# Low-part split of three gate-weight chunks of the last branch moved from VectorE to a ScalarE negation plus an accumulating GpSimd DMA

A Trainium2 kernel in raw Bass, reviewed for correctness before it was run.

## The reference

~~~python
import math
import jax, jax.numpy as jnp
from jax import lax
import numpy as np
D_MODEL = 1024
BATCH = 1
SEQ = 512
DEPTH = 1
N_BRANCH = 4
MIX_WIDTH = D_MODEL // N_BRANCH
EPS = 1e-6
Q_BLOCK = 128
A_HEAD_DIM = 64
A_HEADS = MIX_WIDTH // A_HEAD_DIM
IDX_HEADS = 8
IDX_DIM = 32
TOPK_MAX = 256
POOL_WINDOWS = (2, 4, 8, 16)
POOL_GROUPS = len(POOL_WINDOWS)
POOL_GROUP_DIM = MIX_WIDTH // POOL_GROUPS
GMLP_CHUNK = 128
GMLP_GROUPS = 4
GMLP_GROUP_DIM = MIX_WIDTH // GMLP_GROUPS
SB_HEAD_DIM = 64
SB_HEADS = MIX_WIDTH // SB_HEAD_DIM
D_FF = ((8 * D_MODEL + 3 * 256 - 1) // (3 * 256)) * 256
SPLIT_SIZES = (
    MIX_WIDTH, MIX_WIDTH, MIX_WIDTH,
    IDX_HEADS * IDX_DIM,
    IDX_DIM,
    IDX_HEADS,
    MIX_WIDTH,
    MIX_WIDTH, MIX_WIDTH,
    MIX_WIDTH, MIX_WIDTH, MIX_WIDTH,
    N_BRANCH * D_MODEL,
)
D_IN = sum(SPLIT_SIZES)
kernel_name = "hybrid_gated_dsa_pool_gmlp_stickbreak"
def _split_points():
    return [int(c) for c in np.cumsum(np.array(SPLIT_SIZES))[:-1]]
def rms_norm(x, g):
    xf = x.astype(jnp.float32)
    y = xf * lax.rsqrt(jnp.mean(xf * xf, axis=-1, keepdims=True) + EPS)
    return (y * g.astype(jnp.float32)).astype(x.dtype)
def layer_norm(x, g):
    xf = x.astype(jnp.float32)
    mu = jnp.mean(xf, axis=-1, keepdims=True)
    xc = xf - mu
    y = xc * lax.rsqrt(jnp.mean(xc * xc, axis=-1, keepdims=True) + EPS)
    return (y * g.astype(jnp.float32)).astype(x.dtype)
def sparse_indexed_attention(q, k, v, q_idx, k_idx, w_idx, q_norm, k_norm):
    B, S, H, Dh = q.shape
    topk = min(TOPK_MAX, S // 4)
    q = rms_norm(q, q_norm)
    k = rms_norm(k, k_norm)
    scale = Dh ** -0.5
    n_blocks = S // Q_BLOCK
    s_pos = jnp.arange(S)
    k_idx_f = k_idx.astype(jnp.float32)
    def block(i):
        start = i * Q_BLOCK
        qb = lax.dynamic_slice_in_dim(q, start, Q_BLOCK, axis=1)
        qib = lax.dynamic_slice_in_dim(q_idx, start, Q_BLOCK, axis=1).astype(jnp.float32)
        wb = lax.dynamic_slice_in_dim(w_idx, start, Q_BLOCK, axis=1).astype(jnp.float32)
        t_pos = start + jnp.arange(Q_BLOCK)
        head_scores = jax.nn.relu(jnp.einsum('bthd,bsd->bths', qib, k_idx_f))
        idx_score = jnp.einsum('bth,bths->bts', wb, head_scores)
        causal = s_pos[None, :] <= t_pos[:, None]
        idx_score = jnp.where(causal[None], idx_score, -jnp.inf)
        _, sel = lax.top_k(idx_score, topk)
        valid = sel <= t_pos[None, :, None]
        k_sel = jax.vmap(lambda kk, ii: kk[ii])(k, sel)
        v_sel = jax.vmap(lambda vv, ii: vv[ii])(v, sel)
        logits = jnp.einsum('bthd,btkhd->bhtk', qb, k_sel).astype(jnp.float32) * scale
        logits = jnp.where(valid[:, None], logits, -jnp.inf)
        p = jax.nn.softmax(logits, axis=-1).astype(v.dtype)
        return jnp.einsum('bhtk,btkhd->bthd', p, v_sel)
    out = lax.map(block, jnp.arange(n_blocks))
    return out.transpose(1, 0, 2, 3, 4).reshape(B, S, H * Dh)
def multiscale_pool(p, w_grp, scale):
    B, S, _ = p.shape
    pg = p.reshape(B, S, POOL_GROUPS, POOL_GROUP_DIM).astype(jnp.float32)
    csum = jnp.pad(jnp.cumsum(pg, axis=1), ((0, 0), (1, 0), (0, 0), (0, 0)))
    pos = jnp.arange(S)
    means = []
    for g, w in enumerate(POOL_WINDOWS):
        lo_idx = jnp.maximum(pos + 1 - w, 0)
        cnt = jnp.minimum(pos + 1, w).astype(jnp.float32)
        means.append((csum[:, 1:, g] - csum[:, lo_idx, g]) / cnt[None, :, None])
    pooled = jnp.stack(means, axis=2) - pg
    y = jnp.einsum('bsgc,gcd->bsgd', pooled, w_grp.astype(jnp.float32))
    return (y.reshape(B, S, MIX_WIDTH) * scale.astype(jnp.float32)).astype(p.dtype)
def chunked_spatial_gating(u, v, ln_g, w_s, b_s):
    B, S, _ = v.shape
    v = layer_norm(v, ln_g)
    vg = v.reshape(B, S // GMLP_CHUNK, GMLP_CHUNK, GMLP_GROUPS, GMLP_GROUP_DIM)
    mask = jnp.tril(jnp.ones((GMLP_CHUNK, GMLP_CHUNK), dtype=w_s.dtype))
    mixed = jnp.einsum('gts,bnsgd->bntgd', w_s * mask[None], vg)
    mixed = mixed + b_s.T[None, None, :, :, None]
    return u * mixed.reshape(B, S, MIX_WIDTH)
def stick_breaking_attention(q, k, v):
    B, S, H, Dh = q.shape
    scale = Dh ** -0.5
    n_blocks = S // Q_BLOCK
    s_pos = jnp.arange(S)
    def block(i):
        start = i * Q_BLOCK
        qb = lax.dynamic_slice_in_dim(q, start, Q_BLOCK, axis=1)
        t_pos = start + jnp.arange(Q_BLOCK)
        z = jnp.einsum('bthd,bshd->bhts', qb, k).astype(jnp.float32) * scale
        strict = (s_pos[None, :] < t_pos[:, None])[None, None]
        log_1m = jnp.where(strict, jax.nn.log_sigmoid(-z), 0.0)
        tail = lax.cumsum(log_1m, axis=3, reverse=True) - log_1m
        a = jnp.where(strict, jnp.exp(jax.nn.log_sigmoid(z) + tail), 0.0)
        return jnp.einsum('bhts,bshd->bthd', a.astype(v.dtype), v)
    out = lax.map(block, jnp.arange(n_blocks))
    return out.transpose(1, 0, 2, 3, 4).reshape(B, S, H * Dh)
def hybrid_mixer(h, w_in, q_norm, k_norm, pool_w, pool_scale,
                 gm_norm, gm_ws, gm_b, w_branch, w_out):
    B, S, _ = h.shape
    z = h @ w_in
    (aq, ak, av, iq, ik, iw, pin, gu, gv, sq, sk, sv, gl) = jnp.split(z, _split_points(), axis=-1)
    o_a = sparse_indexed_attention(
        aq.reshape(B, S, A_HEADS, A_HEAD_DIM), ak.reshape(B, S, A_HEADS, A_HEAD_DIM),
        av.reshape(B, S, A_HEADS, A_HEAD_DIM), iq.reshape(B, S, IDX_HEADS, IDX_DIM),
        ik, iw, q_norm, k_norm)
    o_b = multiscale_pool(pin, pool_w, pool_scale)
    o_c = chunked_spatial_gating(jax.nn.gelu(gu), jax.nn.gelu(gv), gm_norm, gm_ws, gm_b)
    o_d = stick_breaking_attention(
        sq.reshape(B, S, SB_HEADS, SB_HEAD_DIM), sk.reshape(B, S, SB_HEADS, SB_HEAD_DIM),
        sv.reshape(B, S, SB_HEADS, SB_HEAD_DIM))
    o = jnp.stack([o_a, o_b, o_c, o_d], axis=2)
    proj = jnp.einsum('bsnw,nwd->bsnd', o, w_branch)
    gate = jax.nn.sigmoid(gl.astype(jnp.float32)).reshape(B, S, N_BRANCH, D_MODEL)
    merged = jnp.sum(gate.astype(proj.dtype) * proj, axis=2)
    return merged @ w_out
def swiglu_ffn(h, w_gate, w_up, w_down):
    return (jax.nn.silu(h @ w_gate) * (h @ w_up)) @ w_down
def setup_inputs(seed: int = 0) -> dict:
    key = jax.random.key(seed)
    ks = jax.random.split(key, 17)
    f32 = jnp.float32
    def nrm(k, shape, s):
        return jax.random.normal(k, shape, f32) * s
    return {
        "x": nrm(ks[0], (BATCH, SEQ, D_MODEL), 1.0),
        "mix_norm": 1.0 + nrm(ks[1], (DEPTH, D_MODEL), 0.05),
        "w_in": nrm(ks[2], (DEPTH, D_MODEL, D_IN), D_MODEL ** -0.5),
        "attn_q_norm": 1.0 + nrm(ks[3], (DEPTH, A_HEAD_DIM), 0.05),
        "attn_k_norm": 1.0 + nrm(ks[4], (DEPTH, A_HEAD_DIM), 0.05),
        "pool_w": nrm(ks[5], (DEPTH, POOL_GROUPS, POOL_GROUP_DIM, POOL_GROUP_DIM), POOL_GROUP_DIM ** -0.5),
        "pool_scale": 1.0 + nrm(ks[6], (DEPTH, MIX_WIDTH), 0.05),
        "gmlp_norm": 1.0 + nrm(ks[7], (DEPTH, MIX_WIDTH), 0.05),
        "gmlp_w_s": nrm(ks[8], (DEPTH, GMLP_GROUPS, GMLP_CHUNK, GMLP_CHUNK), GMLP_CHUNK ** -0.5),
        "gmlp_b": 1.0 + nrm(ks[9], (DEPTH, GMLP_GROUPS, GMLP_CHUNK), 0.1),
        "w_branch": nrm(ks[10], (DEPTH, N_BRANCH, MIX_WIDTH, D_MODEL), MIX_WIDTH ** -0.5),
        "w_out": nrm(ks[11], (DEPTH, D_MODEL, D_MODEL), D_MODEL ** -0.5),
        "ffn_norm": 1.0 + nrm(ks[12], (DEPTH, D_MODEL), 0.05),
        "w_ffn_gate": nrm(ks[13], (DEPTH, D_MODEL, D_FF), D_MODEL ** -0.5),
        "w_ffn_up": nrm(ks[14], (DEPTH, D_MODEL, D_FF), D_MODEL ** -0.5),
        "w_ffn_down": nrm(ks[15], (DEPTH, D_FF, D_MODEL), D_FF ** -0.5),
    }
def reference(x, mix_norm, w_in, attn_q_norm, attn_k_norm, pool_w, pool_scale,
              gmlp_norm, gmlp_w_s, gmlp_b, w_branch, w_out, ffn_norm,
              w_ffn_gate, w_ffn_up, w_ffn_down):
    for l in range(DEPTH):
        h = rms_norm(x, mix_norm[l])
        x = x + hybrid_mixer(h, w_in[l], attn_q_norm[l], attn_k_norm[l], pool_w[l],
                             pool_scale[l], gmlp_norm[l], gmlp_w_s[l], gmlp_b[l],
                             w_branch[l], w_out[l])
        h = rms_norm(x, ffn_norm[l])
        x = x + swiglu_ffn(h, w_ffn_gate[l], w_ffn_up[l], w_ffn_down[l])
    return x
_drawn_inputs = setup_inputs
def setup_inputs(seed=0):
    import zlib
    import numpy as np
    out = dict(_drawn_inputs(seed))
    spreads = {}
    factors = {'attn_q_norm': 8.0,
     'attn_k_norm': 8.0,
     'gmlp_norm': 5.109,
     'pool_scale': 3.996,
     'gmlp_b': 2.821,
     'ffn_norm': 3.755}
    for name, (base, spread) in spreads.items():
        noise = np.random.default_rng([zlib.crc32(name.encode()), seed]).standard_normal(out[name].shape)
        drawn = base * np.exp(spread * noise) if base else spread * noise
        out[name] = __import__('jax').numpy.asarray(drawn.astype(out[name].dtype))
    for name, factor in factors.items():
        out[name] = (out[name] * factor).astype(out[name].dtype)
    return out
~~~

## The kernel before

This version passed the check below.

Parts that the change does not touch are left out, as marked.

~~~python
import itertools
from contextlib import ExitStack
import concourse.bass as bass
from concourse import mybir
ALU = mybir.AluOpType
ACT = mybir.ActivationFunctionType
AX = mybir.AxisListType
F32 = mybir.dt.float32
F32R = mybir.dt.float32r
P = 128
EPS = 1e-6
TOPK = 128
POOL_WINDOWS = (2, 4, 8, 16)
PAD = POOL_WINDOWS[-1]
HEADS = 4
HEAD_DIM = 64
IDX_HEADS = 8
IDX_DIM = 32
OUTSIDE = -3.0e38
TAKEN = -3.4e38
BETWEEN = -3.2e38
MASKED = -1.0e30
def hybrid_layer(nc, x, mix_norm, w_in, attn_q_norm, attn_k_norm, pool_w, pool_scale, gmlp_norm,
                 gmlp_w_s, gmlp_b, w_branch, w_out, ffn_norm, w_ffn_gate, w_ffn_up, w_ffn_down, out):
    _, SEQ, D = x.shape
    N_BRANCH, MIX = w_branch.shape[1:3]
    D_FF = w_ffn_gate.shape[2]
    TT = SEQ // P
    KT = D // P
    MT = MIX // P
    CW = 256
    CT = CW // P
    CHUNK = KT * CW
    HALF = D // 2
    KC = CHUNK // HALF
    SCALE = float(HEAD_DIM) ** -0.5
# ... lines 37 to 44 left out
    IK = P // 2
# ... lines 46 to 52 left out
    BRANCHES = (2, 1, 3, 0)
    O_SET = (0, 1, 2, 0)
    for m, n in enumerate(BRANCHES):
        proj = ("proj", w_branch[0, n].rearrange("(k p) d -> p k d", p=P), MT, D, m)
        if m > 0:
            chunks.append(proj)
        for q in range(D // CW):
            chunks.append(("rows", in_cols(w_in, col["gl"] + n * D + q * CW), KT, CW, ("gate", m, q)))
        if m == 0:
            chunks.append(proj)
    def acc_chunks(w, k0, nk, group):
        for half in range(2):
            sizes = [min(KC, nk - k) for k in range(0, nk, KC)]
            if half and nk % KC:
                sizes[-2:] = reversed(sizes[-2:])
            for k, kn in zip(itertools.accumulate(sizes, initial=0), sizes):
                src = w[0, (k0 + k) * P:(k0 + k + kn) * P, half * HALF:(half + 1) * HALF]
                chunks.append(("acc", src.rearrange("(k p) d -> p k d", p=P), kn, HALF,
                               (group + half, k, k == 0, k + kn == nk)))
    acc_chunks(w_out, 0, KT, 0)
    MIXER_CHUNKS = len(chunks)
    PROJ_AT = [c for c in range(MIXER_CHUNKS) if chunks[c][0] == "proj"]
    PAIRS = [D_FF // CW // 2, (D_FF // CW + 1) // 2]
    FF_PART = CT * PAIRS[0]
    HIDDEN = CT * max(PAIRS)
    part_at, down_at = [], []
    for part, pairs in enumerate(PAIRS):
        part_at.append(len(chunks))
        for i in range(pairs):
            for w in (w_ffn_gate, w_ffn_up):
                chunks.append(("ffn", in_cols(w, (part * PAIRS[0] + i) * CW), KT, CW, None))
        down_at.append(len(chunks))
        if part == 0:
            chunks.extend([("down", None, KC, HALF, None)] * 9)
    QT = KC
    assert PAIRS[0] * CT == 2 * QT + CT and PAIRS[1] * CT == 3 * QT and QT * HALF == CHUNK
    DOWN = len(chunks)
    def down_block(stage, k0, half, n=QT):
        r0 = (stage * FF_PART + k0) * P
        return w_ffn_down[0, r0:r0 + n * P, half * HALF:(half + 1) * HALF].rearrange("(k p) d -> p k d", p=P)
    FIRST_DOWN = down_at[0]
# ... lines 94 to 98 left out
    DOWN_SRC = {DB11: down_block(1, 0, 0), DB21: down_block(1, QT, 0), DPL: down_block(1, 2 * QT, 0),
# ... lines 100 to 102 left out
    NC = len(chunks)
    DOWN_UNITS = (((F11, "A11", (6, 7), True), (FLEFT, "plain1", (2, 3), False), (F21, "A12", (2, 3), False),
# ... lines 105 to 111 left out
    UNITS = len(DOWN_UNITS[0])
    def unit_tile(stage, n, t):
        return 2 * UNITS * stage + 2 * n + t + 1
    LAST_UNIT = {c: max((stage, n) for stage in range(2) for n, u in enumerate(DOWN_UNITS[stage]) if u[0] == c)
                 for first in (FIRST_DOWN, DOWN) for c in range(first, first + 9)}
    PART_LO = tuple({name: n + 1 for n, name in enumerate(order.split())}
                    for order in ("A12 A11 S2 S3 S1 A22 S4", "A11 A12 S2 S3 S1 A22 S4"))
    X_SUMS = 12
    X_BASE = (2 * TT, 2 * TT + X_SUMS)
    def raw_count(c):
        return c // 2 + 1 - (4 if c > FIRST_DOWN else 0)
    PLAIN = [MIXER_CHUNKS, MIXER_CHUNKS + 1]
    for c in PLAIN:
        chunks[c] = ("plain",) + chunks[c][1:]
    WINO = [c for c in range(NC) if chunks[c][0] == "ffn"]
# ... lines 127 to 132 left out
    QUAD = KT // 2 * P
    W_COLS = 14 * QUAD
    A11, A12, A22, S3, S2, S1, S4 = range(7)
    AQ, AK, AVAL, GVAL = 2, 3, 4, 5
    assert [chunks[c][4] for c in (AQ, AK, AVAL, GVAL)] == ["aq", "ak", "av", "gv"]
    PAIR_AT = {AQ: 2, AK: 0, AVAL: 1, GVAL: 2}
    PAIR_END = {AQ: AK, AVAL: GVAL}
    SUMS_OFF, UP_OFF = 80, 80
    HIGH_OFF = 96
    def hi_pad(c):
        return HIGH_OFF if chunks[c][0] == "ffn" or c == PLAIN[0] else 0
    def w_at(c):
        if c in PAIR_AT:
            return PAIR_AT[c] * CHUNK
# ... lines 147 to 166 left out
    with ExitStack() as ctx:
# ... lines 168 to 176 left out
        def sem(name):
            return ctx.enter_context(nc.semaphore(name))
        KB = 1024
        VECS = KT + 2 * MT + 2
        NORMS = 2 * TT * HEADS + TT
# ... lines 182 to 188 left out
        LINE = 512
        top[0] += LINE // 4
        W_PHASE = top[0] % LINE
        F_PHASE = (W_PHASE + 4 * HIGH_OFF - LINE // 8) % LINE
# ... lines 193 to 218 left out
        PW = PAD + SEQ
# ... lines 220 to 234 left out
        TWO = top[0]
# ... lines 236 to 238 left out
        T_START = in_phase(top[0] + 4 * (W_COLS + HIGH_OFF), F_PHASE)
# ... lines 240 to 242 left out
        AV = top[0]
# ... lines 244 to 262 left out
        KEPT = SEQ * 5 // 2 + 4
        STICK = SEQ * 5 // 2
# ... lines 265 to 309 left out
        MIXN, PSC, GMN, QN, KN = 0, KT, KT + MT, KT + 2 * MT, KT + 2 * MT + 1
        bank = [ctx.enter_context(nc.psum_tensor(f"bank{i}", [P, 512], F32)) for i in range(8)]
# ... lines 312 to 318 left out
        A_BLOCK = {"A11": (slice(0, QT), T1ST), "A21": (slice(0, QT), T2ND), "A12": (slice(QT, 2 * QT), T1ST),
                   "A22": (slice(QT, 2 * QT), T2ND)}
        PLAIN_TILES = (slice(2 * QT, 2 * QT + CT), slice(2 * QT, 3 * QT))
        S_PLACE = {"S1": 2, "S2": 1, "S4": 0, "S3": 3}
# ... lines 323 to 352 left out
                return raw[:, (F11 if c != FT1 else F11 + 1) % 2, :]
            whole = {FT2: f22, FT4: f21, F21: f21, DT3: b12, DT1: b11, DT4: b21, DB22: b22}
            return whole[c][:, :] if c in whole else raw[:, c % 2, :]
        def first_weights(second):
            ks = slice(KT // 2 * second, KT // 2 * (second + 1))
            both = w_hi[:, 0:KT * P].rearrange("p (k c) -> p k c", c=P)[:, ks]
            return both[:, :, 0:IK], both[:, :, IK:P], raw[:, 0, 0:KT * IK].rearrange("p (k c) -> p k c", c=IK)[:, ks]
        def hidden_tile(pair, j):
            return CT * (pair - (PAIRS[0] if pair >= PAIRS[0] else 0)) + j
        def raw_quad(c, j, kk):
            return raw[:, c % 2, :].rearrange("p (kk k j c) -> p kk k j c", kk=2, k=KT // 2, j=CT)[:, kk, :, j, :]
        def quad(w, c, s, n=1):
            at = w_at(c) + s * QUAD + (hi_pad(c) if w is w_hi else 0)
            return w[:, at:at + n * QUAD]
        def pair_of(c):
            part = int(c >= part_at[1])
            i = c - part_at[part]
            return part * PAIRS[0] + i // 2, i % 2
        names = """raw0 raw1 hi_ready lo_ready acc_chunks filled taken0 taken1
            x0 x1s x2 x3 vec_in ws_in gb_in pw_in gain_in x_back const_made corr_made tril_made
            squares_summed var_ready root_ready dve_step pool_step act_step
            rstd_ready h_scaled h_last_scaled h_turned h_hi_ready h_lo_ready vec_turned ws_ready ws_turned
            iw_turned iw_ready mix_in second_hi second_lo ik_moved ik_hi_ready ik_lo_ready first_lo iq_hi_ready iq_stacked iq_lo_stacked idx_filled relu_ready relu_used
            q_hi_ready k_hi_ready stacks_ready rows_zeroed
            qk_scaled qk_turned qk_evac
            v_normed mix_filled mixed_ready windows_summed pooled_ready pool_hi_ready pool_lo_ready pool_filled
            o_hi_ready o_lo_ready sv_hi_ready ones_made sb_filled kept_ready kept_masked beta_ready beta_masked left_ready broken sb_turned
            x1_squared first_hi weight_hi_ready weight_lo_ready sb_out sb_second_ready sb_summed
            bias_ready logits_filled biased_ready prob_summed prob_ready prob_turned
            probT_ready attn_out gated proj_added mg_hi_ready mg_lo_ready
            acc_filled x1_taken h2_scaled h2_turned h2_hi_ready h2_lo_ready h2_copied
            t_made t_hi_ready t_lo_ready sum_made quad_hi_ready quad_lo_ready product_done
            c11_seeded seventh_copied c21_seeded c12_seeded c22_ready gate_taken up_taken
            parked f22_in f21_in f12_in f22_again left_in f_right_in x01_in x23_in
            b11_in b12_in b21_in b22_in right_in s_made s_hi_ready part_lo_ready b_sum_made down_tile down_seeded
            a_hi_ready a_lo_ready stored last_taken last_stored""".split()
        S = {n: sem(n) for n in names}
# ... lines 390 to 394 left out
        O_DONE = (2, 4, 8, 10)
        SB_QUERIES = {3: (0, 0, 512, 0), 2: (1, 0, 384, 513), 0: (1, 384, 128, 898), 1: (2, 0, 256, 1027)}
        SB_KEYS = ((0, 0), (1, 0), (2, 0), (1, 384))
        SB_COL = (0, 512, 1024, 896)
        SB_AT = {3: 0, 2: 512, 0: 896, 1: 1024}
        SB_PARTS = ((0, 512), (512, 1024), (1024, 1280))
        SB_SUB = ((3,), (2, 0), (1,))
        def head_rows(h):
            return (slice(0, 64), slice(64, 128))[::1 if h % 2 == 0 else -1]
        LAST_TILE = 1
        X_STORED = ((1, 0, 0), (2, 1, 0), (7, 2, 1), (8, 3, 1), (9, 2, 0), (10, 3, 0), (11, 0, 1), (None, 1, 1))
        LAST = (slice(HALF, HALF + HALF // 2), slice(HALF + HALF // 2, D))
        D_SLOT, A_SLOT = 10, 16
        SHARED_PROJ, SHARED_TILES = PROJ_AT[2], 3
        assert (SHARED_PROJ - 1 - A_SLOT) % 2 == 0 and SHARED_PROJ - 1 < A_SLOT + 2 * TT
        IDX_SLOT = 2
        IK_ROWS = IDX_DIM + IDX_HEADS
        def split_early(c):
            return IDX_SLOT <= c - 2 < IDX_SLOT + 4
        def wait_taken(eng, f):
# ... lines 415 to 418 left out
        def wait_used(eng, c, beside=False):
            kind, _, _, _, what = chunks[c]
            if kind == "ffn":
                eng.wait_ge(S["product_done"], 7 * (wino_index[c] + 1) - (1 if beside else 0))
            elif kind == "down":
                eng.wait_ge(S["down_tile"], unit_tile(*LAST_UNIT[c], 1))
            elif kind != "acc":
                eng.wait_ge(filled, fill_at[c + 1])
            elif what[3]:
                eng.wait_ge(S["acc_filled"], TT * (what[0] + 1))
            else:
                eng.wait_ge(S["acc_chunks"], sum(k[0] == "acc" and not k[4][3] for k in chunks[:c + 1]))
        @block.sync
        def _(sp):
            def load_x(t):
                sp.dma_start(x_sb[:, t, :], x[0, t * P:(t + 1) * P, :]).then_inc(x_ready[t], 16)
            def load(c):
                _, src, nk, cols, _ = chunks[c]
                if c in (part_at[1], part_at[1] + 1):
                    sp.wait_ge(lo_ready, (FT1, F22)[c - part_at[1]] + 1)
                elif c >= 2:
                    sp.wait_ge(lo_ready, c - 1)
                dst = raw[:, c % 2, 0:nk * cols].rearrange("p (k c) -> p k c", c=cols)
                sp.dma_start(dst, src).then_inc(raw_ready[c % 2], 16)
            load_x(0)
            load_x(1)
            sp.wait_ge(x_ready[0], 16)
            load(0)
            load(1)
            load_x(2)
            load_x(3)
            for c in range(2, MIXER_CHUNKS):
                if c == 4:
                    sp.wait_ge(S["iq_hi_ready"], MT)
                    for block_ in (0, 2):
                        for q in range(4):
                            sp.dma_start(iq_stack[32 * block_:32 * block_ + 32, q::4, :].bitcast(F32),
                                         iq_hi[32 * q:32 * q + 32, :, :].bitcast(F32)).then_inc(S["iq_stacked"], 16)
                load(c)
# ... lines 458 to 476 left out
            load_block(f21[:, :], 0, QT, 0, "f21_in")
            sp.wait_ge(lo_ready, F11)
            load_block(raw[:, (F11 + 1) % 2, :], 0, 0, 1, "f12_in")
            wait_used(sp, before_at(FLEFT))
            load_block(weights_of(FLEFT), 0, 2 * QT, 0, "left_in", CT)
            sp.wait_ge(lo_ready, FT2 + 1)
            sp.wait_ge(S["b_sum_made"], 4)
            sp.dma_start(x_sb[:, 0:2, :], tokens[:, 0:2, :]).then_inc(S["x01_in"], 16)
            sp.wait_ge(lo_ready, FT3 + 1)
            load_block(raw[:, F11 % 2, :], 0, QT, 1, "f22_again")
            sp.wait_ge(lo_ready, FT4 + 1)
            sp.dma_start(x_sb[:, 2:4, :], tokens[:, 2:4, :]).then_inc(S["x23_in"], 16)
            load(part_at[1])
            wait_used(sp, before_at(FRIGHT))
            load_block(weights_of(FRIGHT), 0, 2 * QT, 1, "f_right_in", CT)
            for c in range(part_at[1] + 1, DPL):
                load(c)
            sp.wait_ge(S["product_done"], 7 * (len(WINO) - 1) + 1)
            load_block(b11[:, :], 1, 0, 0, "b11_in")
            load_block(b12[:, :], 1, 0, 1, "b12_in")
            load(DPL)
            sp.wait_ge(S["product_done"], 7 * len(WINO))
            load_block(b22[:, :], 1, QT, 1, "b22_in")
            load_block(b21[:, :], 1, QT, 0, "b21_in")
            sp.wait_ge(lo_ready, DPL + 1)
            sp.dma_start(raw[:, DPR % 2, :].rearrange("p (k c) -> p k c", c=HALF), DOWN_SRC[DPR])\
                .then_inc(S["right_in"], 16)
# ... lines 504 to 513 left out
        def _(pool):
# ... lines 515 to 579 left out
            for h in range(HEADS):
                for n, (_, _, w, at) in enumerate(SB_QUERIES.values()):
                    pool.wait_ge(S["kept_ready"], TT * h + n + 1)
                    masked(kept[:, at + w - P:at + w], 1.0).then_inc(S["kept_masked"], 1)
                for n, (i, (_, _, w, _)) in enumerate(SB_QUERIES.items()):
                    pool.wait_ge(S["beta_ready"], 3 * h + (1, 2, 2, 3)[n])
                    masked(beta[:, SB_AT[i] + w - P:SB_AT[i] + w], 0.0).then_inc(S["beta_masked"], 1)
                for n, (i, (_, _, w, at)) in enumerate(SB_QUERIES.items()):
                    pool.wait_ge(S["left_ready"], TT * h + n + 1)
                    pool.wait_ge(S["beta_masked"], TT * h + n + 1)
                    v = beta[:, SB_AT[i]:SB_AT[i] + w]
                    pool.tensor_tensor(v, v, kept[:, at + 1:at + w + 1], ALU.mult).then_inc(S["broken"], 1)
            for m in range(1, N_BRANCH):
                for d in range(KT):
                    y = (m - 1) * KT + d
                    pool.wait_ge(S["gated"], y + 1)
                    if m > 1:
                        pool.wait_ge(S["proj_added"], y + 1 - KT)
                    pool.tensor_tensor(merged[:, d, :], merged[:, d, :], two[:, y % 2, :], ALU.add)\
                        .then_inc(S["proj_added"], 1)
        @block.scalar
        def _(act):
            nact = nc.scalar
            steps = [0]
            def link(ins):
                steps[0] += 1
                ins.then_inc(S["act_step"], 1)
                act.wait_ge(S["act_step"], steps[0])
            def split(c):
                n = chunks[c][2] * chunks[c][3]
                act.wait_ge(raw_ready[c % 2], 16 * raw_count(c))
                if before_at(c) is not None:
                    wait_used(act, before_at(c))
                at = w_at(c) + hi_pad(c)
                nact.activation(w_hi[:, at:at + n], raw[:, c % 2, 0:n], ACT.Copy).then_inc(hi_ready, 1)
            def split_half(c, second):
                n = chunks[c][2] * chunks[c][3] // 2
                part = slice(n * second, n * (second + 1))
                if not second:
                    act.wait_ge(raw_ready[c % 2], 16 * raw_count(c))
                    wait_used(act, before_at(c))
                ins = nact.activation(w_hi[:, w_at(c) + part.start:w_at(c) + part.stop], raw[:, c % 2, part], ACT.Copy)
                if second:
                    ins.then_inc(hi_ready, 1)
            roots = [0]
            def take_root(at):
                roots[0] += 1
                act.wait_ge(S["var_ready"], roots[0])
                nact.activation(root[:, at], stat[:, at], ACT.Sqrt).then_inc(S["root_ready"], 1)
            nact.preload_act_table_set("sqrt_and_others")
            def squares_of(t, cols=slice(0, D)):
                act.wait_ge(x_ready[t], 16)
                nact.activation((act_junk, act_junk2)[t // 2][:, t % 2, cols], x_sb[:, t, cols], ACT.Square,
                                accum_out=stat[:, t:t + 1])\
# ... lines 634 to 644 left out
            def split_first(second):
                high, _, whole = first_weights(second)
                nact.activation(high, whole, ACT.Copy).then_inc(hi_ready if second else S["first_hi"], 1)
            def h_high(half):
                cols = slice(half * SEQ // 2, (half + 1) * SEQ // 2)
                for k in range(KT):
# ... lines 651 to 654 left out
                    nact.activation(h_hi[:, k, cols], bank[3 + n % 5][:, 0:SEQ // 2], ACT.Copy,
                                    scale=vcol[:, MIXN + k:MIXN + k + 1]).then_inc(S["h_hi_ready"], 1)
            squares_of(0)
            squares_of(1, slice(0, HALF))
# ... lines 659 to 664 left out
            for q in range(4):
                at = slice(q * CHUNK // 4, (q + 1) * CHUNK // 4)
                nact.activation(w_hi[:, w_at(1) + at.start:w_at(1) + at.stop], raw[:, 1, at], ACT.Copy)\
                    .then_inc(hi_ready if q == 3 else S["second_hi"], 1)
            squares_of(2)
            squares_of(3)
# ... lines 671 to 674 left out
            split(AK)
            def stack_high(queries, src, heads, scale):
                for x in range(2):
                    own = slice(64 * x, 64 * x + 64)
# ... lines 679 to 682 left out
            def merged_high(d):
                act.wait_ge(S["proj_added"], (N_BRANCH - 2) * KT + d + 1)
                if d == 0:
                    act.wait_ge(S["attn_out"], TT)
                nact.activation(mg_hi[:, d, :], merged[:, d, :], ACT.Copy).then_inc(S["mg_hi_ready"], 1)
            def branch_tiles(c):
                m = chunks[c][4]
                halves_at = (SHARED_TILES + 1, SHARED_TILES + 2) if c == SHARED_PROJ else (1, 4)
                for d in range(SHARED_TILES if c == SHARED_PROJ else 0, KT):
# ... lines 692 to 696 left out
                    else:
                        act.wait_ge(S["gated"], (m - 2) * KT + d + 1)
                    act.wait_ge(filled, f + 1)
                    nact.activation(branch[:, d, :], bank[f % 2][:, :], ACT.Copy).then_inc(taken[f % 2], 1)
            def evac(c):
                kind, _, _, _, what = chunks[c]
                for f in range(fill_at[c], fill_at[c + 1]):
                    j = f - fill_at[c]
                    b = bank[2] if (what, j) == ("iq", 1) else bank[f % 2]
                    if f == fill_at[c + 1] - 1 and D_SLOT + 2 <= c < D_SLOT + HEADS + 2:
                        stick_second(c - D_SLOT - 2)
                    act.wait_ge(filled, f + 1)
                    if what == "ik":
                        nact.activation(relu[0:IK_ROWS, 0, :], b[IK:IK + IK_ROWS, :], ACT.Copy).then_inc(S["ik_moved"], 1)
# ... lines 711 to 772 left out
            def turned_qk(which):
                for pair in range(2):
# ... lines 775 to 777 left out
                    nact.activation((qT, kT)[which][:, pair, :], bank[2 + 2 * which + pair][:, :], ACT.Copy,
                                    scale=vcol[:, v:v + 1]).then_inc(S["qk_evac"], 1)
            def kept_parts(h):
                if h == 0:
# ... lines 782 to 816 left out
            def turned_prob(b):
                w = P * (b + 1)
                for h in range(HEADS):
# ... lines 820 to 822 left out
                    nact.activation(probT[:, h, 0:w], bank[2 + h][:, 0:w], ACT.Copy).then_inc(S["probT_ready"], 1)
            def out_parts(filled_sem, count, branch, b0, scale):
                for i in range(MT):
                    act.wait_ge(filled_sem, count)
# ... lines 827 to 907 left out
            def square(a):
# ... lines 909 to 912 left out
                nact.activation(two[:, a % 2, :], x_sb[:, t, half * HALF:(half + 1) * HALF], ACT.Square,
                                accum_out=sums[:, a:a + 1]).then_inc(S["squares_summed"], 1)
            act.wait_ge(S["proj_added"], (N_BRANCH - 1) * KT)
            split(MIXER_CHUNKS)
            for a in range(TT):
# ... lines 918 to 933 left out
            def wino_split(c, step):
# ... lines 935 to 940 left out
                elif step == 1:
                    nact.activation(quad(w_hi, c, A22), raw_quad(c, 1, 1), ACT.Copy).then_inc(hi_ready, 1)
                elif step == 2:
                    act.wait_ge(S["sum_made"], 4 * m + 3)
# ... lines 945 to 966 left out
            def block_split(c):
                wait_used(act, before_at(c), c in (F21, DB21))
                nact.activation(w_hi[:, w_at(c):w_at(c) + w_size(c)], weights_of(c), ACT.Copy).then_inc(hi_ready, 1)
            def sum_high(stage, name, made):
                act.wait_ge(S["s_made"], 4 * stage + made)
# ... lines 972 to 1004 left out
            for j in range(CT):
                act.wait_ge(filled, fill_at[PLAIN[0]] + j + 1)
                gated(0, j, bank[(fill_at[PLAIN[0]] + j) % 2])
            split_ahead(WINO[0], 0, 1)
# ... lines 1009 to 1073 left out
            for t in range(2):
                act.wait_ge(S["x1_taken"], X_BASE[1] + 4 + 2 * t)
                seed(1, 6, t, 4 + t)
            block_split(DB22)
            act.wait_ge(S["last_taken"], 2)
            act.dma_start(out[0, LAST_TILE * P:(LAST_TILE + 1) * P, LAST[1]], x_sb[:, LAST_TILE, LAST[1]])\
                .then_inc(S["last_stored"], 16)
            act.wait_ge(S["last_stored"], 16)
        @block.vector
        def _(dve):
            vec = nc.vector
            steps = [0]
            def link(ins):
                steps[0] += 1
                ins.then_inc(S["dve_step"], 1)
                dve.wait_ge(S["dve_step"], steps[0])
            def split(c):
                n = chunks[c][2] * chunks[c][3]
                dve.wait_ge(hi_ready, c + 1)
                at = slice(w_at(c), w_at(c) + n)
                high = slice(at.start + hi_pad(c), at.stop + hi_pad(c))
                vec.tensor_tensor(w_lo[:, at], raw[:, c % 2, 0:n], w_hi[:, high].bitcast(F32), ALU.subtract)\
                    .then_inc(lo_ready, 1)
            def split_half(c, second):
                n = chunks[c][2] * chunks[c][3] // 2
                part = slice(n * second, n * (second + 1))
                at = slice(w_at(c) + part.start, w_at(c) + part.stop)
                dve.wait_ge(hi_ready, c + 1)
                ins = vec.tensor_tensor(w_lo[:, at], raw[:, c % 2, part], w_hi[:, at].bitcast(F32), ALU.subtract)
                ins.then_inc(lo_ready if second else S["dve_step"], 1)
                steps[0] += not second
            roots = [0]
            def inverse_root(at):
                roots[0] += 1
                dve.wait_ge(S["root_ready"], roots[0])
                a, v, r, w = newton[:, at], stat[:, at], rstd[:, at], root[:, at]
                link(vec.reciprocal(r, w))
# ... lines 1111 to 1115 left out
            def normed(half):
# ... lines 1117 to 1124 left out
                if half == 0:
                    link(vec.tensor_tensor(stat[:, 1:2], stat[:, 1:2], stat[:, TT:TT + 1], ALU.add))
                vec.tensor_scalar(stat[:, ts], stat[:, ts], 1.0 / D, EPS, ALU.mult, ALU.add).then_inc(S["var_ready"], 1)
                inverse_root(ts)
                for cols in (slice(0, HALF), slice(HALF, D)):
# ... lines 1130 to 1143 left out
            for second in range(2):
                dve.wait_ge(hi_ready if second else S["first_hi"], 1)
                high, low, whole = first_weights(second)
                vec.tensor_tensor(low, whole, high.bitcast(F32), ALU.subtract)\
                    .then_inc(lo_ready if second else S["first_lo"], 1)
                if not second:
                    h_low(0, range(0, 3))
            h_low(0, range(3, KT))
            for q in range(4):
# ... lines 1153 to 1156 left out
                else:
                    dve.wait_ge(hi_ready, 2)
                vec.tensor_tensor(w_lo[:, to], raw[:, 1, at], w_hi[:, to].bitcast(F32), ALU.subtract)\
                    .then_inc(lo_ready if q == 3 else S["second_lo"], 1)
            normed(1)
            h_low(1, range(KT))
            split(AQ)
            split(AK)
            def constants():
                dve.wait_ge(S["corr_made"], 1)
                link(vec.reciprocal(ramp[:, :, :], ramp[:, :, :]))
                for i in range(MT):
                    link(vec.tensor_scalar(ramp[:, i, :], ramp[:, i, :], window[:, i:i + 1], None, ALU.mult))
            def stack_low(queries, src, heads, low, scale):
                for x in range(2):
                    own, other = slice(64 * x, 64 * x + 64), slice(64 - 64 * x, 128 - 64 * x)
# ... lines 1173 to 1180 left out
            def indexer(b):
                w = P * (b + 1)
                acc = score[:, score_at[b]:score_at[b] + w]
                for h in range(IDX_HEADS):
# ... lines 1185 to 1188 left out
                    vec.scalar_tensor_tensor(out=acc, in0=relu[:, n % 4, 0:w], scalar=iw[:, b, h:h + 1],
                                             in1=causal[:, SEQ - w:SEQ] if h == 0 else acc,
                                             op0=ALU.mult, op1=ALU.add).then_inc(S["relu_used"], 1)
                dve.wait_ge(S["relu_used"], IDX_HEADS * b)
            def take_top(b, rounds, last=False):
# ... lines 1194 to 1200 left out
            def norm_sums():
# ... lines 1202 to 1210 left out
                for t in range(TT):
                    link(vec.bn_aggr(mv[:, t, :], bn[:, t, :]))
                vec.tensor_scalar(stat[:, 32:NORMS], mv[:, :, 1], EPS, None, ALU.add).then_inc(S["var_ready"], 1)
            def norm_scale():
                inverse_root(slice(0, NORMS))
# ... lines 1216 to 1250 left out
            def pool_low():
                dve.wait_ge(S["pool_hi_ready"], 1)
                vec.tensor_tensor(pw_lo[:, :, :], pw[:, :, :], pw_hi[:, :, :].bitcast(F32), ALU.subtract)
                vec.tensor_tensor(mean_lo[:, :, PAD:PW], pin[:, :, PAD:PW], mean_hi[:, :, :].bitcast(F32), ALU.subtract)\
                    .then_inc(S["pool_lo_ready"], 1)
            def out_parts(branch, b0, scale):
                for i in range(MT):
                    dve.wait_ge(S["o_hi_ready"], O_DONE[branch] - MT + i + 1)
# ... lines 1259 to 1305 left out
            def shared_tiles(c):
                for d in range(SHARED_TILES):
                    f = fill_at[c] + d
                    dve.wait_ge(S["gated"], (chunks[c][4] - 2) * KT + d + 1)
                    dve.wait_ge(filled, f + 1)
                    vec.tensor_copy(branch[:, d, :], bank[f % 2][:, :]).then_inc(taken[f % 2], 1)
            def normalised(b):
# ... lines 1313 to 1370 left out
                vec.tensor_tensor(mg_lo[:, d, :], merged[:, d, :], mg_hi[:, d, :].bitcast(F32), ALU.subtract)\
                    .then_inc(S["mg_lo_ready"], 1)
            def gated(c):
                _, m, q = chunks[c][4]
                for j in range(CT):
                    d = CT * q + j
                    y = (m - 1) * KT + d
                    if q == 0:
                        wait_taken(dve, fill_at[PROJ_AT[m]] + d)
                    wait_taken(dve, fill_at[c] + j)
                    v = two[:, y % 2, :]
                    vec.tensor_tensor(v, v, branch[:, d, :], ALU.mult).then_inc(S["gated"], 1)
                    if m == N_BRANCH - 1 and d > 0:
                        merged_low(d - 1)
                if m == N_BRANCH - 1 and q == D // CW - 1:
                    merged_low(KT - 1)
            for c in range(MIXER_CHUNKS):
                kind, _, _, _, what = chunks[c]
                if AK < c + 1 < MIXER_CHUNKS and (kind, what) != ("proj", 0) and not split_early(c + 1):
                    split(c + 1)
                if what == "ik":
                    dve.wait_ge(S["ik_moved"], 1)
                    vec.tensor_tensor(ikw[0:IK_ROWS, :], bank[0][0:IK_ROWS, :], relu[0:IK_ROWS, 0, :], ALU.add)\
                        .then_inc(taken[0], 1)
                if what == "iq":
                    for j in range(MT):
                        dve.wait_ge(S["iq_hi_ready"], j + 1)
                        b = (fill_at[c] + j) % 2
                        vec.tensor_tensor(iq_lo[:, j, :], bank[2 if j else b][:, :], iq_hi[:, j, :].bitcast(F32),
                                          ALU.subtract).then_inc(taken[b], 1)
                    dve.wait_ge(S["ik_hi_ready"], 1)
                    vec.tensor_tensor(ik_stack[64:96, :], ikw[0:32, :], ik_stack[0:32, :].bitcast(F32),
                                      ALU.subtract).then_inc(S["ik_lo_ready"], 1)
                if what == "sq":
                    dve.wait_ge(S["o_lo_ready"], O_DONE[0])
                if what in ("sq", "sk"):
                    for j in range(MT):
# ... lines 1408 to 1429 left out
                if (kind, what) == ("proj", 0):
                    for d in range(KT):
                        if d in (3, 6):
                            split_half(c + 1, d == 6)
                        f = fill_at[c] + d
                        dve.wait_ge(filled, f + 1)
                        if d == 0:
                            wait_chunk_taken(dve, c - 1)
# ... lines 1438 to 1443 left out
                if kind == "acc" and what[0] == 0 and what[3]:
                    for t in range(TT):
# ... lines 1446 to 1449 left out
                        v = x_sb[:, t, (what[0] % 2) * HALF:(what[0] % 2 + 1) * HALF]
                        vec.tensor_tensor(v, v, acc_bank(a)[:, :], ALU.add).then_inc(S["x1_taken"], 1)
                slot(c)
            def h2_low(t):
# ... lines 1454 to 1464 left out
            def add_half(t):
                dve.wait_ge(S["acc_filled"], TT + t + 1)
                v = x_sb[:, t, HALF:D]
                vec.tensor_tensor(v, v, acc_bank(TT + t)[:, :], ALU.add).then_inc(S["x1_taken"], 1)
            def variance(t):
                dve.wait_ge(S["squares_summed"], 4 + TT + t + 1)
                vec.scalar_tensor_tensor(out=stat[:, t:t + 1], in0=sums[:, TT + t:TT + t + 1], scalar=1.0 / D,
                                         in1=stat[:, t:t + 1], op0=ALU.mult, op1=ALU.add).then_inc(S["var_ready"], 1)
            def scaled(t):
                vec.scalar_tensor_tensor(out=h2[:, t, :], in0=x_sb[:, t, :], scalar=rstd[:, t:t + 1],
# ... lines 1475 to 1516 left out
            def weight_sums(c):
# ... lines 1518 to 1521 left out
                wait_used(dve, before_at(c))
                vec.tensor_tensor(s1, raw_quad(c, 1, 0), raw_quad(c, 1, 1), ALU.add).then_inc(S["sum_made"], 1)
                vec.tensor_tensor(s3, raw_quad(c, 0, 0), raw_quad(c, 1, 0), ALU.subtract).then_inc(S["sum_made"], 1)
                dve.wait_ge(S["sum_made"], 4 * m + 1)
# ... lines 1526 to 1528 left out
            def weight_lows(c, step):
# ... lines 1530 to 1535 left out
                elif step == 1:
                    dve.wait_ge(hi_ready, c + 1)
                    vec.tensor_tensor(quad(w_lo, c, A22).rearrange("p (k c) -> p k c", c=P), raw_quad(c, 1, 1),
                                      quad(w_hi, c, A22).bitcast(F32).rearrange("p (k c) -> p k c", c=P), ALU.subtract)                        .then_inc(lo_ready, 1)
                else:
                    s = (S3, S1)[step - 2]
# ... lines 1542 to 1563 left out
            def left_sum(stage, name, a, b, op, made, products=0):
                if products:
                    dve.wait_ge(S["product_done"], 7 * (len(WINO) - 1) + products)
                if made:
                    dve.wait_ge(S["s_made"], 4 * stage + made)
# ... lines 1569 to 1573 left out
            def block_low(c):
                dve.wait_ge(hi_ready, c + 1)
                at = slice(w_at(c), w_at(c) + w_size(c))
                vec.tensor_tensor(w_lo[:, at], weights_of(c), w_hi[:, at].bitcast(F32), ALU.subtract).then_inc(lo_ready, 1)
            def block_sum(dst, a, b):
                vec.tensor_tensor(dst, a, b, ALU.subtract).then_inc(S["b_sum_made"], 1)
            def add_tile(stage, n, t, token_tile, half, since=0):
                dve.wait_ge(S["down_tile"], unit_tile(stage, n, t))
                dve.wait_ge(S["x1_taken"], X_BASE[stage] + since)
                v = x_sb[:, token_tile, half * HALF:(half + 1) * HALF]
                vec.tensor_tensor(v, v, bank[DOWN_UNITS[stage][n][2][t]][:, :], ALU.add).then_inc(S["x1_taken"], 1)
            def first_down():
                dve.wait_ge(S["f12_in"], 16)
                dve.wait_ge(lo_ready, F11 + 1)
                b11_, b12_, b21_, b22_ = raw[:, F11 % 2, :], raw[:, (F11 + 1) % 2, :], f21[:, :], f22[:, :]
                block_sum(b12_, b12_, b11_)
# ... lines 1590 to 1599 left out
                block_sum(b11_, b22_, b11_)
                dve.wait_ge(lo_ready, F21 + 1)
                block_sum(b21_, b21_, b22_)
                block_low(FT3)
# ... lines 1604 to 1640 left out
            for c in WINO:
# ... lines 1642 to 1656 left out
                dve.wait_ge(S["up_taken" if up else "gate_taken"], CT * pair)
                vec.tensor_tensor(f1[:, T1ST], first[:, T1ST], seventh[:, up, :], ALU.add).then_inc(S["c21_seeded"], 1)
                if m == 0:
                    for j in range(CT):
# ... lines 1661 to 1746 left out
        def _(pe):
# ... lines 1748 to 2128 left out
            LOWER, UPPER = slice(0, KT // 2), slice(KT // 2, KT)
# ... lines 2130 to 2175 left out
            SEEDED = ({1: 1, 2: 1, 4: 3, 8: 5, 9: 5}, {1: 1, 4: 3, 7: 5, 8: 5})
# ... lines 2177 to 2209 left out
_INS = ["x", "mix_norm", "w_in", "attn_q_norm", "attn_k_norm", "pool_w", "pool_scale", "gmlp_norm", "gmlp_w_s",
        "gmlp_b", "w_branch", "w_out", "ffn_norm", "w_ffn_gate", "w_ffn_up", "w_ffn_down"]
def kernel(**inputs):
# ... lines 2213 to 2218 left out
    for name in _INS:
        a = _np.ascontiguousarray(inputs[name])
        arrays[f"in_{name}_dram"] = a
        args.append(nc.dram_tensor(f"in_{name}_dram", a.shape, _mybir.dt.from_np(a.dtype), kind="ExternalInput").ap())
    shape = inputs["x"].shape
    args.append(nc.dram_tensor("out_0_dram", shape, _mybir.dt.float32, kind="ExternalOutput").ap())
# ... lines 2225 to 2228 left out
~~~

## The change

The change takes work off VectorE at the end of the mixer. For the last three gate chunks of the final branch, ScalarE writes the rounded high part and then its negative into `w_lo`. An accumulating DMA from the GpSimd queue adds the raw weights, leaving raw minus high. The sync engine waits for that DMA and then raises `lo_ready`, so the consumers keep the chunk count they already use.

~~~diff
--- before.py
+++ after.py
@@ -71,8 +71,9 @@
                                (group + half, k, k == 0, k + kn == nk)))
     acc_chunks(w_out, 0, KT, 0)
     MIXER_CHUNKS = len(chunks)
     PROJ_AT = [c for c in range(MIXER_CHUNKS) if chunks[c][0] == "proj"]
+    ADDED = [c for c in range(MIXER_CHUNKS) if chunks[c][0] == "rows" and chunks[c][4][:2] == ("gate", N_BRANCH - 1)][1:]
     PAIRS = [D_FF // CW // 2, (D_FF // CW + 1) // 2]
     FF_PART = CT * PAIRS[0]
     HIDDEN = CT * max(PAIRS)
     part_at, down_at = [], []
@@ -367,9 +368,9 @@
         def pair_of(c):
             part = int(c >= part_at[1])
             i = c - part_at[part]
             return part * PAIRS[0] + i // 2, i % 2
-        names = """raw0 raw1 hi_ready lo_ready acc_chunks filled taken0 taken1
+        names = """raw0 raw1 hi_ready lo_ready minus_high low_added acc_chunks filled taken0 taken1
             x0 x1s x2 x3 vec_in ws_in gb_in pw_in gain_in x_back const_made corr_made tril_made
             squares_summed var_ready root_ready dve_step pool_step act_step
             rstd_ready h_scaled h_last_scaled h_turned h_hi_ready h_lo_ready vec_turned ws_ready ws_turned
             iw_turned iw_ready mix_in second_hi second_lo ik_moved ik_hi_ready ik_lo_ready first_lo iq_hi_ready iq_stacked iq_lo_stacked idx_filled relu_ready relu_used
@@ -435,8 +436,12 @@
             def load(c):
                 _, src, nk, cols, _ = chunks[c]
                 if c in (part_at[1], part_at[1] + 1):
                     sp.wait_ge(lo_ready, (FT1, F22)[c - part_at[1]] + 1)
+                elif c - 2 in ADDED:
+                    sp.wait_ge(S["low_added"], 16 * (ADDED.index(c - 2) + 1))
+                    sp.wait_ge(lo_ready, c - 2)
+                    sp.sem_inc(lo_ready, 1)
                 elif c >= 2:
                     sp.wait_ge(lo_ready, c - 1)
                 dst = raw[:, c % 2, 0:nk * cols].rearrange("p (k c) -> p k c", c=cols)
                 sp.dma_start(dst, src).then_inc(raw_ready[c % 2], 16)
@@ -594,8 +599,13 @@
                     y = (m - 1) * KT + d
                     pool.wait_ge(S["gated"], y + 1)
                     if m > 1:
                         pool.wait_ge(S["proj_added"], y + 1 - KT)
+                    if m == N_BRANCH - 1 and d % CT == 0 and d // CT < len(ADDED):
+                        c = ADDED[d // CT]
+                        pool.wait_ge(S["minus_high"], d // CT + 1)
+                        pool.dma_start(w_lo[:, w_at(c):w_at(c) + CHUNK], raw[:, c % 2, :], accum_op=ALU.add)\
+                            .then_inc(S["low_added"], 16)
                     pool.tensor_tensor(merged[:, d, :], merged[:, d, :], two[:, y % 2, :], ALU.add)\
                         .then_inc(S["proj_added"], 1)
         @block.scalar
         def _(act):
@@ -611,8 +621,11 @@
                 if before_at(c) is not None:
                     wait_used(act, before_at(c))
                 at = w_at(c) + hi_pad(c)
                 nact.activation(w_hi[:, at:at + n], raw[:, c % 2, 0:n], ACT.Copy).then_inc(hi_ready, 1)
+                if c in ADDED:
+                    nact.activation(w_lo[:, at:at + n], raw[:, c % 2, 0:n], ACT.Copy, scale=-1.0)\
+                        .then_inc(S["minus_high"], 1)
             def split_half(c, second):
                 n = chunks[c][2] * chunks[c][3] // 2
                 part = slice(n * second, n * (second + 1))
                 if not second:
@@ -1088,8 +1101,10 @@
                 ins.then_inc(S["dve_step"], 1)
                 dve.wait_ge(S["dve_step"], steps[0])
             def split(c):
                 n = chunks[c][2] * chunks[c][3]
+                if c - 1 in ADDED:
+                    dve.wait_ge(lo_ready, c)
                 dve.wait_ge(hi_ready, c + 1)
                 at = slice(w_at(c), w_at(c) + n)
                 high = slice(at.start + hi_pad(c), at.stop + hi_pad(c))
                 vec.tensor_tensor(w_lo[:, at], raw[:, c % 2, 0:n], w_hi[:, high].bitcast(F32), ALU.subtract)\
@@ -1385,9 +1400,9 @@
                 if m == N_BRANCH - 1 and q == D // CW - 1:
                     merged_low(KT - 1)
             for c in range(MIXER_CHUNKS):
                 kind, _, _, _, what = chunks[c]
-                if AK < c + 1 < MIXER_CHUNKS and (kind, what) != ("proj", 0) and not split_early(c + 1):
+                if AK < c + 1 < MIXER_CHUNKS and (kind, what) != ("proj", 0) and not split_early(c + 1) and c + 1 not in ADDED:
                     split(c + 1)
                 if what == "ik":
                     dve.wait_ge(S["ik_moved"], 1)
                     vec.tensor_tensor(ikw[0:IK_ROWS, :], bank[0][0:IK_ROWS, :], relu[0:IK_ROWS, 0, :], ALU.add)\
~~~

## The check

The check is the build for the chip, then a run in the instruction-level simulator with its race detector on. The run must end, and the outputs must be finite and agree with the reference within bounds. The ways it can end:

A. it passes
B. a data race: two accesses to the same memory (SBUF, PSUM or DRAM) that nothing orders, a PSUM bank conflict among them
C. a semaphore race: a wait that different increments can meet, or an increment or clear that is not ordered with a wait and can change what the wait sees
D. deadlock or hang: instructions wait on each other for ever, whether the build finds the cycle, the simulator stops, or the run times out
E. NaN or inf turns up in an output or on the way
F. wrong values: finite, but they differ from the reference by more than the check allows
G. a read of memory that was never written or still holds another tile's data, or an access out of bounds
H. the build refuses the kernel: no space, an operand or instruction that the hardware rules do not allow, or a check of the builder such as low-precision accumulation
I. the chip stops the program with an error

## The review, before the run

**Which chunks.** The visible indices and asserts suggest 11 input chunks (0-10), then gates 11-14, proj 15, proj 16, gates 17-20, proj 21, gates 22-25, proj 26, gates 27-30 and acc 31-34. This agrees with the `SHARED_PROJ - 1 - A_SLOT` assert. So `ADDED` = [28, 29, 30]. Each has 8·256 = 2048 columns = `CHUNK`, and `hi_pad` is 0, so the ACT and DMA slices match in shape and place.

**`lo_ready` now has two incrementers.**
- DVE's split(27) brings it to 28.
- load(30), load(31) and load(32) wait `low_added` 16, 32 and 48 and `lo_ready` 28, 29 and 30. Each then increments, giving 29, 30 and 31.
- DVE's split(31) waits `lo_ready` 31 through `if c - 1 in ADDED` before giving 32.
- The increments form one chain. All three loads lie inside `range(2, MIXER_CHUNKS)`.

**`low_added`.** The DMA for 29 follows gated 19, which needs PE chunk 28, hence `lo_ready` 29, hence `low_added` 16. DMAs therefore never overlap on this semaphore. The DMA for 30 follows the same way.

**`w_lo`.** The earlier reader is PE. ACT writes after `wait_used(act, before_at(c))`, which covers the earlier chunk's high and low matmuls. The DMA waits `minus_high`. PE reads after `lo_ready`, raised only once all 16 increments have arrived. That full count is what the Trainium skill's DMA page ("DMA: Bandwidth & Descriptors") requires. The region is fully written before the accumulate reads it.

**`raw`.** Both activations and the DMA read it. The overwriting load(c+2) waits `low_added`. The first activation is ordered by being ahead of the second on ACT. The existing `split_half` already relies on that order.

**Deadlock, the new long chain.**
- Pool issues at d = 0, 2, 4 after gated 17, 19, 21, waiting `minus_high` 1, 2, 3.
- The old DVE waited on `hi_ready` for chunk c+1 before gated(c). ACT's split(c+1) therefore cannot depend on gated(c), so `minus_high` arrives.
- PE chunk 28 needs gated 17, which needs no chunk later than 27; `merged_low` is skipped at d = 0.
- Chunk 29 needs gated 19, which follows `merged_low(0)` and so `merged_high(0)`. The two-slot `two` buffer already forced that ahead of the evacuation of d = 4. A hang would need `merged_high(0)` to sit between the filled wait of d = 4 and its store, in lines not shown.
- `attn_out` must be complete before proj 26, which uses branch 0.
- DVE's split(31) now precedes gated(30) and depends on SP reaching load(32). That needs DMA 30 and gated 21, given in iteration 29. An SP wait on later work between load(31) and load(32), in unseen lines, would break it. None is visible.

**Who calls split.** Act's `minus_high` is only in `split`, not `split_half`. Halves appear to be used for the chunk after a projection (27), and `[1:]` leaves that out. DVE skips 28-30 in the visible call of its chunk loop.

**Numerics.** Assuming symmetric rounding, Copy with scale -1.0 gives exactly minus the high part. Adding raw gives the same difference as VectorE's subtract, then at most the same rounding to float32r.

**Build rules, the least trusted place.** This is `pool.dma_start(w_lo[...], raw[...], accum_op=ALU.add)`. The destination appears to be float32r and the source is float32, so the transfer casts and accumulates together. The same skill page allows each only on the GpSimd queue, which is used here. It says nothing against both at once, but does not confirm it. A row is 2048 elements, exactly the stated compute-unit maximum on trn2. The GpSimd descriptor scratch also has to be available; the construction lines are hidden. Two extra semaphores bring the named list to roughly 140, below the 256 on the core, of which some are reserved.

**Pool's adds.** `merged` and `two` keep their waits; the DMA touches neither.

Chances: A 61%, B 5%, C 5%, D 9%, E 1%, F 4%, G 1%, H 13%, I 1%.

Forecast: A

## The result

The version passed the check.

## An earlier try

An earlier version of this change failed with a semaphore race:

~~~text
SemaphoreRace: DVE (I-2639) increments semaphore 103:lo_ready from 31 to 32 and is not ordered after PE (I-5742)'s wait for it >= 31, which can be met by SP (I-234) (incremented it to 31) and also by this update: on hardware the wait may pass after either.
~~~

From that version to this one:

~~~diff
--- before.py
+++ after.py
@@ -1096,18 +1096,20 @@
         def _(dve):
             vec = nc.vector
             steps = [0]
             def link(ins):
                 steps[0] += 1
                 ins.then_inc(S["dve_step"], 1)
                 dve.wait_ge(S["dve_step"], steps[0])
             def split(c):
                 n = chunks[c][2] * chunks[c][3]
+                if c - 1 in ADDED:
+                    dve.wait_ge(lo_ready, c)
                 dve.wait_ge(hi_ready, c + 1)
                 at = slice(w_at(c), w_at(c) + n)
                 high = slice(at.start + hi_pad(c), at.stop + hi_pad(c))
                 vec.tensor_tensor(w_lo[:, at], raw[:, c % 2, 0:n], w_hi[:, high].bitcast(F32), ALU.subtract)\
                     .then_inc(lo_ready, 1)
             def split_half(c, second):
                 n = chunks[c][2] * chunks[c][3] // 2
                 part = slice(n * second, n * (second + 1))
                 at = slice(w_at(c) + part.start, w_at(c) + part.stop)
~~~

## Which parts matter

Each of these was run through the same check:

- the change without its part at lines 439 to 439 (from `elif c >= 2:`) of the kernel before: deadlocked ("DeadlockException: Deadlock detected! / simulate(): machine quiescent with 13 timeline(s) still parked — deadlock: /   core 0 I-1234: parked on SemWait { wait: SyncWait { sync_type: semaphore, id: 107, ant_name: Some("filled"), wait_mode: sem_ge_imm, wait_value: Some(80), wait_reg: None }, receive_overhead_ns: 4 }")
- the change without its part at lines 598 to 598 (from `pool.tensor_tensor(merged[:, d, :], merged[:, d, :], two[:, y % 2, :],`) of the kernel before: deadlocked ("DeadlockException: Deadlock detected! / simulate(): machine quiescent with 13 timeline(s) still parked — deadlock: /   core 0 I-1234: parked on SemWait { wait: SyncWait { sync_type: semaphore, id: 107, ant_name: Some("filled"), wait_mode: sem_ge_imm, wait_value: Some(80), wait_reg: None }, receive_overhead_ns: 4 }")
- the change without its part at lines 615 to 615 (from `def split_half(c, second):`) of the kernel before: deadlocked ("DeadlockException: Deadlock detected! / simulate(): machine quiescent with 14 timeline(s) still parked — deadlock: /   core 0 I-1232: parked on SemWait { wait: SyncWait { sync_type: semaphore, id: 196, ant_name: Some("proj_added"), wait_mode: sem_ge_imm, wait_value: Some(17), wait_reg: None }, receive_overhead_ns: 4 }")

## Why

The change passes because `lo_ready` stays a single ordered count although two engines now raise it, and because every part of the new relay supplies an increment that a later part needs.

**The count.** The tool text of the earlier try fixes the numbers: SP raises `lo_ready` to 31 and DVE raises it from 31 to 32. That agrees with `ADDED` = 28, 29, 30.
- DVE's split of chunk 27 makes it 28.
- `load(30)`, `load(31)` and `load(32)` on SP each run `sp.wait_ge(lo_ready, c - 2)` (28, 29, 30) and then `sp.sem_inc(lo_ready, 1)`, making 29, 30 and 31.
- DVE's `split(31)` makes 32.

**The slip that broke it.** In the earlier try `split(31)` waited only on `hi_ready`. Its increment could then arrive while the count was 30, and PE's wait for 31 could pass on chunk 31's low part while chunk 30's accumulate was unfinished. The check reported a semaphore race. `if c - 1 in ADDED: dve.wait_ge(lo_ready, c)` holds DVE back until the count is 31, so only SP can take it there. SP's own wait on `c - 2` does the same job at the other hand-over.

**The relay.** The DMA raises `low_added` by 16, while `lo_ready` counts chunks by one, so SP converts. Three runs show that each stage is needed.
- Without the SP part, `load(30)` waits for `lo_ready` 29. DVE skips `split(28)`, so nothing visible raises it.
- Without the Pool part, SP stops at `low_added` 16, and `lo_ready` stays at 28 again. Both runs leave a wait on `filled` 80 parked. That fits the first fill of chunk 28 if chunks 0 to 10 give 21 fills; the fill table is left out.
- Without the ACT part, `minus_high` never rises. Pool reaches `pool.wait_ge(S["minus_high"], d // CT + 1)` at m = 3, d = 0, ahead of the add that would raise `proj_added` to 17. The parked wait for 17 has the value that `merged_high(0)` computes: (4 − 2)·8 + 0 + 1. If it is that wait, ACT waits for Pool's add, and Pool for an increment that no longer exists.

**No cycle in the whole version.** In the DVE loop `split(31)` comes before `slot(30)`. It needs the DMA of chunk 30, issued at d = 4 after `gated` reaches 21. Tile d = 4 belongs to the gate chunk with q = 2, chunk 29, so it does not depend on chunk 30. Moving each DMA two tiles later would make it wait for the chunk whose low part it makes (not run).

**Buffers.** ACT fills `w_lo` with minus the high part, and Pool waits for that before the accumulate reads the destination. SP reloads the `raw` slot only after all 16 increments of `low_added`, so the DMA has finished reading. DVE skips these chunks through `c + 1 not in ADDED`; keeping its split would give these chunks another writer of `w_lo` and another raiser of `lo_ready` (not run).

**Not settled.** The pass shows values within bounds, not that the new low part equals VectorE's subtraction bit for bit. The dtype of `w_lo`, PE's waits and `slot` are in lines left out. No run shows whether the change saves time.

## On a chip

The Trainium skill's page "DMA: Bandwidth & Descriptors" allows accumulate and cast on the GpSimd queue, but does not speak of a transfer that does both, if `w_lo` is float32r, nor of its rounding. It gives 2048 elements as the compute unit's maximum on trn2, and each partition row here has exactly 2048. Nothing shown runs this DMA on a chip.

## The review in hindsight

The forecast was right. The deciding step was the list under "`lo_ready` now has two incrementers", which ran the count from 28 to 32 and found a wait at both hand-overs between DVE and SP. It named `if c - 1 in ADDED` as the line ordering the last one, and the earlier try failed for lack of exactly that line.

The trace of the long chain also held: the DMA for chunk 30 needs `gated` 21, which is given before DVE blocks in `split(31)`. The three runs with a part left out agree with its account of who feeds `minus_high`, `low_added` and `lo_ready`.

Its largest remaining doubt, the accumulating DMA with a possible cast, was closed for this check by the build and the run and could not be closed from the lines printed. No real flaw stands out.

## What to carry to other kernels

When part of a counted stream of increments moves to another engine, list the count value by value and name the engine that supplies each one. At every change of engine where a consumer waits for a count before the total, the new increment must be ordered after the count its predecessor leaves, here by a wait on that count; without that order such a consumer can pass on the wrong increment, as the earlier try showed. When a DMA's 16 increments must feed a counter that steps by one, as here through a relay on a third engine, check that the relay waits for the full 16 and that every stage is present: each is a required supplier, and leaving any one of the three out deadlocked this kernel.
